# Reworked adaLN setup phase: PE/DVE split of the modulation products, and the order and PSUM placement of the setup transposes and modulation columns

A Trainium2 kernel in raw Bass, reviewed for correctness before it was run.

## The reference

~~~python
import jax, jax.numpy as jnp
from jax import lax
import numpy as np
D_MODEL = 1024
BATCH = 1
SEQ = 1024
DEPTH = 1
CHUNK = 64
D_MIX = D_MODEL
A_DIM = D_MIX // 4
A_HEADS = 4
A_HEAD_DIM = A_DIM // A_HEADS
GMLP_BLOCK = 128
B_HEADS = 4
B_DV = (D_MIX // 2) // B_HEADS
B_DK = B_DV // 2
B_KDIM = B_HEADS * B_DK
B_VDIM = B_HEADS * B_DV
GLA_RANK = 16
GLA_TAU = 16.0
C_DIM = D_MIX - A_DIM - B_VDIM
CONV_WIDTH = 3
P_SIZES = (2 * A_DIM, B_KDIM, B_KDIM, B_VDIM, GLA_RANK, B_VDIM, C_DIM, C_DIM, C_DIM)
P_IN = sum(P_SIZES)
P_SPLITS = tuple(int(s) for s in np.cumsum(P_SIZES)[:-1])
N_EXPERTS = 32
N_GROUPS = 4
EXPERTS_PER_GROUP = N_EXPERTS // N_GROUPS
TOP_K = 2
D_FF_EXPERT = 512
EXPERT_BLOCK = 128
EPS = 1e-6
kernel_name = 'hybrid_gmlp_gla_shortconv_groupmoe_adaln'
def rmsnorm(x, g):
    xf = x.astype(jnp.float32)
    y = xf * lax.rsqrt(jnp.mean(xf * xf, axis=-1, keepdims=True) + EPS)
    return (y * g.astype(jnp.float32)).astype(x.dtype)
def spatial_gating(u, v, ln_g, ln_b, w_s, b_s):
    Bn, T, _ = v.shape
    vf = v.astype(jnp.float32)
    mu = jnp.mean(vf, axis=-1, keepdims=True)
    var = jnp.mean((vf - mu) ** 2, axis=-1, keepdims=True)
    vn = ((vf - mu) * lax.rsqrt(var + EPS) * ln_g.astype(jnp.float32) + ln_b.astype(jnp.float32)).astype(v.dtype)
    vn = vn.reshape(Bn, T // GMLP_BLOCK, GMLP_BLOCK, A_HEADS, A_HEAD_DIM)
    pos_chunk = jnp.arange(GMLP_BLOCK) // CHUNK
    mask = pos_chunk[:, None] >= pos_chunk[None, :]
    w = jnp.where(mask, w_s, 0).astype(vn.dtype)
    sv = jnp.einsum('hts,bnshd->bnthd', w, vn) + b_s.T[:, :, None].astype(vn.dtype)
    return u * sv.reshape(Bn, T, A_DIM)
def gla_chunked(q, k, v, glog):
    Bn, T, H, DK = q.shape
    DV = v.shape[-1]
    nC = T // CHUNK
    qf = q.astype(jnp.float32).reshape(Bn, nC, CHUNK, H, DK)
    kf = k.astype(jnp.float32).reshape(Bn, nC, CHUNK, H, DK)
    vf = v.astype(jnp.float32).reshape(Bn, nC, CHUNK, H, DV)
    b = jnp.cumsum(glog.astype(jnp.float32).reshape(Bn, nC, CHUNK, H, DK), axis=2)
    b_ref = b[:, :, CHUNK // 2:CHUNK // 2 + 1]
    b_last = b[:, :, CHUNK - 1:CHUNK]
    scores = jnp.einsum('bnihk,bnjhk->bnhij', qf * jnp.exp(b - b_ref), kf * jnp.exp(b_ref - b))
    causal = jnp.tril(jnp.ones((CHUNK, CHUNK), dtype=bool))
    scores = jnp.where(causal, scores, 0.0)
    o_intra = jnp.einsum('bnhij,bnjhv->bnihv', scores, vf)
    kv = jnp.einsum('bnjhk,bnjhv->bnhkv', kf * jnp.exp(b_last - b), vf)
    decay = jnp.exp(b_last[:, :, 0])
    def step(S, inp):
        dec, kv_c = inp
        return dec[..., None] * S + kv_c, S
    S0 = jnp.zeros((Bn, H, DK, DV), jnp.float32)
    _, S_prev = lax.scan(step, S0, (decay.transpose(1, 0, 2, 3), kv.transpose(1, 0, 2, 3, 4)))
    S_prev = S_prev.transpose(1, 0, 2, 3, 4)
    o_inter = jnp.einsum('bnihk,bnhkv->bnihv', qf * jnp.exp(b), S_prev)
    return (o_intra + o_inter).reshape(Bn, T, H, DV).astype(q.dtype)
def short_conv_mixer(gate_b, gate_c, xin, conv_w, conv_b):
    T = xin.shape[1]
    z = gate_c * xin
    zp = jnp.pad(z, ((0, 0), (CONV_WIDTH - 1, 0), (0, 0)))
    y = conv_b
    for j in range(CONV_WIDTH):
        y = y + conv_w[j] * zp[:, j:j + T]
    return gate_b * y
def hybrid_mixer(h, w_in, w_out, ln_g, ln_b, w_s, b_s, w_gate, b_gate, gla_g, conv_w, conv_b):
    Bn, T, _ = h.shape
    p = h @ w_in
    a_uv, q, k, v, g_lr, og, cb, cc, cx = jnp.split(p, P_SPLITS, axis=-1)
    u, vv = jnp.split(jax.nn.gelu(a_uv, approximate=False), 2, axis=-1)
    y_a = spatial_gating(u, vv, ln_g, ln_b, w_s, b_s)
    glog = jax.nn.log_sigmoid((g_lr @ w_gate + b_gate).astype(jnp.float32)) / GLA_TAU
    o = gla_chunked(q.reshape(Bn, T, B_HEADS, B_DK) * (B_DK ** -0.5),
                    k.reshape(Bn, T, B_HEADS, B_DK),
                    v.reshape(Bn, T, B_HEADS, B_DV),
                    glog.reshape(Bn, T, B_HEADS, B_DK))
    of = o.astype(jnp.float32)
    on = of * lax.rsqrt(jnp.mean(of * of, axis=-1, keepdims=True) + EPS)
    y_b = (on.reshape(Bn, T, B_VDIM) * gla_g.astype(jnp.float32)).astype(h.dtype) * jax.nn.silu(og)
    y_c = short_conv_mixer(cb, cc, cx, conv_w, conv_b)
    return jnp.concatenate([y_a, y_b, y_c], axis=-1) @ w_out
def moe(h, router_w, router_b, w1, w3, w2):
    Bn, T, D = h.shape
    N = Bn * T
    xt = h.reshape(N, D)
    logits = xt.astype(jnp.float32) @ router_w.astype(jnp.float32) + router_b.astype(jnp.float32)
    probs = jax.nn.softmax(logits, axis=-1)
    pg = probs.reshape(N, N_GROUPS, EXPERTS_PER_GROUP)
    gscore = jnp.sum(lax.top_k(pg, 2)[0], axis=-1)
    gidx = lax.top_k(gscore, 1)[1]
    in_group = jnp.take_along_axis(pg, gidx[:, :, None], axis=1)[:, 0]
    top_p, local = lax.top_k(in_group, TOP_K)
    experts = gidx * EXPERTS_PER_GROUP + local
    weights = top_p / jnp.sum(top_p, axis=-1, keepdims=True)
    A = N * TOP_K
    flat_e = experts.reshape(A)
    order = jnp.argsort(flat_e)
    sorted_e = flat_e[order]
    counts = jnp.bincount(flat_e, length=N_EXPERTS)
    padded = ((counts + EXPERT_BLOCK - 1) // EXPERT_BLOCK) * EXPERT_BLOCK
    pad_end = jnp.cumsum(padded)
    pad_start = pad_end - padded
    start = jnp.cumsum(counts) - counts
    dest = pad_start[sorted_e] + (jnp.arange(A) - start[sorted_e])
    n_blocks = -(-A // EXPERT_BLOCK) + N_EXPERTS
    xs = jnp.zeros((n_blocks * EXPERT_BLOCK, D), h.dtype).at[dest].set(xt[order // TOP_K])
    block_e = jnp.minimum(jnp.searchsorted(pad_end, jnp.arange(n_blocks) * EXPERT_BLOCK, side='right'),
                          N_EXPERTS - 1)
    def expert_block(args):
        xb, e = args
        return (jax.nn.silu(xb @ w1[e]) * (xb @ w3[e])) @ w2[e]
    ys = lax.map(expert_block, (xs.reshape(n_blocks, EXPERT_BLOCK, D), block_e)).reshape(-1, D)
    y_assign = jnp.zeros((A, D), h.dtype).at[order].set(ys[dest]).reshape(N, TOP_K, D)
    out = jnp.einsum('nk,nkd->nd', weights.astype(h.dtype), y_assign)
    return out.reshape(Bn, T, D)
def setup_inputs(seed: int = 0) -> dict:
    key = jax.random.key(seed)
    ks = jax.random.split(key, 24)
    def nrm(k, shape, scale):
        return jax.random.normal(k, shape, jnp.float32) * scale
    return {
        'x': nrm(ks[0], (BATCH, SEQ, D_MODEL), 1.0),
        'c': nrm(ks[1], (BATCH, D_MODEL), 1.0),
        'w_ada': nrm(ks[2], (DEPTH, D_MODEL, 6 * D_MODEL), 0.5 * D_MODEL ** -0.5),
        'b_ada': nrm(ks[3], (DEPTH, 6 * D_MODEL), 0.02),
        'g_norm1': 1.0 + nrm(ks[4], (DEPTH, D_MODEL), 0.02),
        'g_norm2': 1.0 + nrm(ks[5], (DEPTH, D_MODEL), 0.02),
        'w_in': nrm(ks[6], (DEPTH, D_MODEL, P_IN), D_MODEL ** -0.5),
        'w_out': nrm(ks[7], (DEPTH, D_MIX, D_MODEL), D_MIX ** -0.5),
        'gmlp_ln_g': 1.0 + nrm(ks[8], (DEPTH, A_DIM), 0.02),
        'gmlp_ln_b': nrm(ks[9], (DEPTH, A_DIM), 0.02),
        'gmlp_ws': nrm(ks[10], (DEPTH, A_HEADS, GMLP_BLOCK, GMLP_BLOCK), GMLP_BLOCK ** -0.5),
        'gmlp_bs': 1.0 + nrm(ks[11], (DEPTH, A_HEADS, GMLP_BLOCK), 0.02),
        'gla_w_gate': nrm(ks[12], (DEPTH, GLA_RANK, B_KDIM), GLA_RANK ** -0.5),
        'gla_b_gate': nrm(ks[13], (DEPTH, B_KDIM), 0.1),
        'gla_norm_g': 1.0 + nrm(ks[14], (DEPTH, B_VDIM), 0.02),
        'conv_w': nrm(ks[15], (DEPTH, CONV_WIDTH, C_DIM), CONV_WIDTH ** -0.5),
        'conv_b': nrm(ks[16], (DEPTH, C_DIM), 0.02),
        'router_w': nrm(ks[17], (D_MODEL, N_EXPERTS), D_MODEL ** -0.5),
        'router_b': nrm(ks[18], (N_EXPERTS,), 0.01),
        'exp_w1': nrm(ks[19], (DEPTH, N_EXPERTS, D_MODEL, D_FF_EXPERT), D_MODEL ** -0.5),
        'exp_w3': nrm(ks[20], (DEPTH, N_EXPERTS, D_MODEL, D_FF_EXPERT), D_MODEL ** -0.5),
        'exp_w2': nrm(ks[21], (DEPTH, N_EXPERTS, D_FF_EXPERT, D_MODEL), D_FF_EXPERT ** -0.5),
        'g_final': 1.0 + nrm(ks[22], (D_MODEL,), 0.02),
    }
def reference(x, c, w_ada, b_ada, g_norm1, g_norm2, w_in, w_out, gmlp_ln_g, gmlp_ln_b,
              gmlp_ws, gmlp_bs, gla_w_gate, gla_b_gate, gla_norm_g, conv_w, conv_b,
              router_w, router_b, exp_w1, exp_w3, exp_w2, g_final):
    for l in range(DEPTH):
        mod = jax.nn.silu(c) @ w_ada[l] + b_ada[l]
        sh1, sc1, gt1, sh2, sc2, gt2 = jnp.split(mod[:, None, :], 6, axis=-1)
        h = rmsnorm(x, g_norm1[l]) * (1.0 + sc1) + sh1
        x = x + gt1 * hybrid_mixer(h, w_in[l], w_out[l], gmlp_ln_g[l], gmlp_ln_b[l], gmlp_ws[l],
                                   gmlp_bs[l], gla_w_gate[l], gla_b_gate[l], gla_norm_g[l],
                                   conv_w[l], conv_b[l])
        h = rmsnorm(x, g_norm2[l]) * (1.0 + sc2) + sh2
        x = x + gt2 * moe(h, router_w, router_b, exp_w1[l], exp_w3[l], exp_w2[l])
    return rmsnorm(x, g_final)
_drawn_inputs = setup_inputs
def setup_inputs(seed=0):
    import zlib
    import numpy as np
    out = dict(_drawn_inputs(seed))
    spreads = {}
    factors = {'g_norm1': 3.429,
     'gmlp_ln_g': 64.0,
     'gmlp_ln_b': 57.44,
     'gmlp_bs': 29.384,
     'gla_b_gate': 3.314,
     'gla_norm_g': 45.815,
     'conv_b': 38.424,
     'router_b': 24.776,
     'g_final': 7.876,
     'g_norm2': 8.0,
     'router_w': 3.067,
     'exp_w1': 3.167,
     'exp_w3': 2.958,
     'exp_w2': 2.973}
    for name, (base, spread) in spreads.items():
        noise = np.random.default_rng([zlib.crc32(name.encode()), seed]).standard_normal(out[name].shape)
        drawn = base * np.exp(spread * noise) if base else spread * noise
        out[name] = __import__('jax').numpy.asarray(drawn.astype(out[name].dtype))
    for name, factor in factors.items():
        out[name] = (out[name] * factor).astype(out[name].dtype)
    return out
~~~

## The kernel before

This version passed the check below.

Parts that the change does not touch are left out, as marked.

~~~python
from contextlib import ExitStack
import concourse.bass as bass
from concourse import mybir
ALU = mybir.AluOpType
ACT = mybir.ActivationFunctionType
AX = mybir.AxisListType.X
F32 = mybir.dt.float32
I32 = mybir.dt.int32
F32R = mybir.dt.float32r
P = 128
EPS = 1e-6
TAU = 16.0
CHUNK = 64
def build(nc, x, c, w_ada, b_ada, g_norm1, g_norm2, w_in, w_out, gmlp_ln_g, gmlp_ln_b, gmlp_ws, gmlp_bs,
          gla_w_gate, gla_b_gate, gla_norm_g, conv_w, conv_b, router_w, router_b, exp_w1, exp_w3, exp_w2,
          g_final, out, cap=P):
    T, D = x.shape[1], x.shape[2]
    TILES = T // P
    KD = D // P
    PIN = w_in.shape[2]
    RANK, KDIM = gla_w_gate.shape[1], gla_w_gate.shape[2]
    VDIM = gla_norm_g.shape[1]
    ADIM = gmlp_ln_g.shape[1]
    CDIM = conv_b.shape[1]
    AH = gmlp_ws.shape[1]
    HD = ADIM // AH
    BH = 4
    DK, DV = KDIM // BH, VDIM // BH
    PAIRS = BH // 2
    E = exp_w1.shape[1]
    FF = exp_w1.shape[3]
    KF = FF // P
    GROUPS = 4
    PER = E // GROUPS
    OVER = 2 * T // cap - 1
    LISTS = T // cap
    NONE = 4 * T
# ... lines 38 to 42 left out
    x2_dram = nc.dram_tensor("x2_dram", (T, D), F32, kind="Internal").ap()
    xn2_dram = nc.dram_tensor("xn2_dram", (T, D), F32, kind="Internal").ap()
    y_dram = nc.dram_tensor("y_dram", (2 * T, D), F32, kind="Internal").ap()
    list_dram = nc.dram_tensor("list_dram", ((LISTS + 1) * cap * E, 1), I32, kind="Internal").ap()
    with ExitStack() as ctx:
        def sb(name, shape, dt=F32):
            return ctx.enter_context(nc.sbuf_tensor(name, shape, dt))[:]
        def sem(name):
            return ctx.enter_context(nc.semaphore(name))
# ... lines 52 to 57 left out
        mod_col = sb("mod_col", [P, 4, KD])
        scale1, scale2 = sb("scale1", [P, KD]), sb("scale2", [P, KD])
        top_w = sb("top_w", [P, TILES, 2])
        count_f = sb("count_f", [P, E])
# ... lines 62 to 81 left out
        LOW, HIGH = 38912, 10588
        arena = [sb("arena_low", [P, LOW])]
        with nc.sbuf_tensor("arena_high", [P, HIGH], F32) as high:
# ... lines 85 to 87 left out
        class Region:
            def __init__(self, start, part=0):
                self.at, self.part = start, part
            def take(self, *dims):
                n = 1
                for d in dims:
                    n *= d
                assert self.at + n <= (LOW, HIGH, HIGH)[self.part], self.at + n
                v = (split if self.part == 2 else arena[self.part])[:, self.at:self.at + n]
                self.at += n
                if len(dims) == 2:
# ... lines 99 to 102 left out
        R = Region(0)
# ... lines 104 to 112 left out
        chunk_ind = R.take(2)
        wsT = R.take(AH, P)
        bs_col = R.take(AH)
        ln_g, ln_b = R.take(ADIM), R.take(ADIM)
# ... lines 117 to 121 left out
        convw, convb = R.take(3, 2), R.take(2)
        g1c, g2c, c_col = R.take(KD), R.take(KD), R.take(KD)
        rev, revg, eidx = R.take(PER), R.take(GROUPS), R.take(E)
        csil = R.take(KD)
# ... lines 126 to 130 left out
        R = Region(0, 1)
        E1, E2, E3, E4 = (R.take(KDIM) for _ in range(4))
        qeT = R.take(2, P)
        x_in, x_nrm = R.take(D), R.take(D)
        hT, h2T = R.take(KD, P), R.take(KD, P)
        qk_sb = R.take(2 * KDIM)
        q1, k2, k3, qe = E1, E2, E3, E4
        dec = R.take(4)
        v_sb = R.take(VDIM)
        uv = R.take(2 * ADIM)
        og = R.take(VDIM)
        lg1, lg2 = R.take(KDIM), R.take(KDIM)
        ccx_sb, cbg_sb, z_sb = R.take(2 * CDIM), R.take(CDIM + RANK), R.take(CDIM)
        zT = R.take(2, P + 2)
        ya = R.take(ADIM)
        yb, vn = x_nrm2[:, 0:VDIM], x_nrm2[:, VDIM:VDIM + ADIM]
        gT = R.take(P)
        sT = R.take(2, PAIRS, P)
        bn6, mv = R.take(6), R.take(2)
        r_ = {n: R.take(E) for n in ("lg", "e", "p", "c", "oh1", "oh2", "p2", "sel1", "sel2", "m", "run", "a", "t")}
        g_ = {n: R.take(GROUPS) for n in ("m1", "m2", "r", "gs", "sel", "t")}
        K_ALONE, K_AMONG = 3, 1
        wada = [Region(o).take(KD, 512) for o in (wout_at, wout_at + KD * 512)]
        Z = Region(mod_at)
        bada = [Z.take(512) for _ in range(2)]
        mod_acc = [Z.take(512) for _ in range(2)]
        mod_row = Z.take(2, D)
        csil_wide = Region(0, 1).take(KD, P)
        W1 = [Region(win_at["qk"]).take(KD, FF), Region(win_at["uv"]).take(KD, FF)]
        W3 = [Region(win_at["ccx"]).take(KD, FF), Region(win_at["og"]).take(KD, FF)]
        W2 = [Region(win_at["v"]).take(KF, D), Region(wout_at).take(KF, D)]
        M_at = wout_at + KF * D
        M = Region(M_at)
        xg = [M.take(D) for _ in range(4)]
        xT = [M.take(KD, P) for _ in range(2)]
        H = Region(0, 2)
        hT_hi, hT_lo = ([H.take(KF, P) for _ in range(2)] for _ in range(2))
        w2_hi, w2_lo = (H.take(KF, D) for _ in range(2))
        sil, hid = M.take(FF), M.take(FF)
        y_sb = [M.take(D) for _ in range(2)]
        V = Region(win_at["v"])
# ... lines 172 to 176 left out
        F = Region(0)
# ... lines 178 to 183 left out
        bank = [ctx.enter_context(nc.psum_tensor(f"bank{i}", [P, 512], F32)) for i in range(8)]
        S = {}
        for n in ("params_ld", "consts", "wout_ld", "c_ld", "csil_ready", "lists_st", "setup_mm", "scale_ready", "loop_ready",
                  "acc_ready", "mod_mm", "mod_evac",
                  "x_ld", "xr_ld", "xss", "ms1", "rs1", "xn_ready", "x_tr", "hT_act", "hT_dve",
                  "qk_mm", "ccx_mm", "cbg_mm", "v_mm", "uv_mm", "og_mm",
                  "g_tr", "gT_ready", "z_mm", "absz", "lnz", "L_ready", "qk_ready", "ccx_ready", "cbg_ready",
# ... lines 191 to 222 left out
        w2_v = exp_w2[0].rearrange("e (p k) f -> e p (k f)", k=KF)
        flat = lambda v: v.rearrange("p k f -> p (k f)")
        def one(v, i):
            return v[i] if isinstance(i, int) else v[bass.ds(i, 1)].rearrange("a p n -> (a p) n")
        def column(v, i):
            return v[:, i:i + 1] if isinstance(i, int) else v[:, bass.ds(i, 1)]
        def tiles(eng, body):
            body(0)
            with eng.Fori(1, TILES - 2) as t:
                body(t)
            body(TILES - 2)
# ... lines 234 to 239 left out
        PARAMS = 14
        MOD = 6 * D // 512
        FIRST = 4
        among = {"qk": 4, "cbg": 5, "v": 6, "uv": 7}
        AMONG = 8
        @block.sync
        def _(sp):
            with nc.allow_non_contiguous_dma(reason="small parameter vectors"):
                sp.dma_start(c_col, c.rearrange("a (p k) -> p (a k)", k=KD)).then_inc(S["c_ld"], 16)
                sp.dma_start(g1c, g_norm1.rearrange("a (p k) -> p (a k)", k=KD)).then_inc(S["c_ld"], 16)
                def ada(n, h):
                    wait(sp, S["mod_mm"], n - 1)
# ... lines 252 to 272 left out
                ):
                    sp.dma_start(dst, src).then_inc(S["params_ld"], 16)
            for n in range(2, FIRST):
                ada(n, n % 2)
# ... lines 277 to 280 left out
            for name, n, parts in groups:
                at_ = 0
                for part in parts:
                    size = RANK if part == "g" else n - RANK * (len(parts) - 1)
                    sp.dma_start(win[name][:, :, at_:at_ + size],
                                 win_v[:, :, col[part]:col[part] + size]).then_inc(win_ld[name], 16)
                    at_ += size
                if name in among:
                    ada(among[name], among[name] % 2)
            with sp.Fori(AMONG // 2, MOD // 2) as i:
                for h in range(2):
                    ada(2 * i + h, h)
            sp.wait_ge(S["mod_mm"], MOD)
            sp.dma_start(wout, wout_v).then_inc(S["wout_ld"], 16)
            sp.wait_ge(S["loop_ready"], 1)
# ... lines 296 to 357 left out
        def _(gp):
# ... lines 359 to 378 left out
            C = CHUNK
# ... lines 380 to 389 left out
            gp.tensor_tensor(tri_ref, tri, tri_ref, ALU.subtract).then_inc(S["consts"], 1)
            def rsqrt(dst, src, n, ready, value, done):
                gp.wait_ge(ready, value)
                gp.tensor_tensor(dst, src, half.to_broadcast([P, n]) if n > 1 else half, ALU.pow).then_inc(done, 1)
            def enlist(t):
                for k in range(2):
                    wait(gp, S[f"list_sc{k}"], 16 * t)
                gp.tensor_copy(aid_now, aid[:, t, :] if isinstance(t, int) else
                               aid[:, bass.ds(t, 1), :].rearrange("p a b -> p (a b)")).then_inc(S["aid_ready"], 1)
                gp.wait_ge(S["aid_ready"], t + 1)
# ... lines 400 to 448 left out
            for e in range(1, 4):
                step(e, e, e // 2)
            with gp.Fori(1, E // 4 - 1) as i:
                for j in range(4):
                    step(4 * i + j, j, 2 * i + j // 2)
            for e in range(E - 4, E + 2):
                step(e, e % 4, e // 2)
            most = gp.value_load(count_i[0:1, 0:1], min_val=0, max_val=T)
            with gp.If(most > cap):
                gp.iota(bidx.rearrange("p a b -> p (a b)"), pattern=[[1, OVER], [0, E]], base=0, channel_multiplier=0,
                        allow_small_or_imprecise_dtypes=True)
                gp.iota(nb, pattern=[[1, OVER]], base=0, channel_multiplier=0,
                        allow_small_or_imprecise_dtypes=True).then_inc(S["ov_iota"], 1)
                gp.wait_ge(S["ov_table"], 1)
                for h in range(2):
                    gp.wait_ge(scat[h], 16 * E // 2)
                with gp.Fori(0, OVER) as b:
                    at_ = gp.value_load(table[0:1, 1, bass.ds(b, 1)], min_val=0, max_val=(LISTS + 1) * E - 1)
                    gp.tensor_copy(gather_idx[:, 0:1], slots_tok.rearrange("p a b -> p (a b)")[:, bass.ds(at_, 1)]).then_inc(S["gidx"], 1)
                    gp.tensor_copy(scatter_idx[:, 0:1], slots.rearrange("p a b -> p (a b)")[:, bass.ds(at_, 1)]).then_inc(S["sidx"], 1)
                    gp.wait_ge(S["gidx"], E + b + 1)
                    gp.wait_ge(S["sidx"], E + b + 1)
                    gp.sem_inc(S["gp_passed"], 1)
                    gp.indirect_dma_start(out=xg[0], out_offset=None, in_=xn2_dram,
                                          in_offset=bass.IndirectOffsetOnAxis(ap=gather_idx[:, 0:1], axis=0),
                                          bounds_check=T - 1, oob_is_err=False).then_inc(S["ov_gather"], 16)
                    gp.wait_ge(S["ov_ysb"], b + 1)
                    gp.sem_inc(S["gp_passed"], 1)
                    gp.indirect_dma_start(out=y_dram, out_offset=bass.IndirectOffsetOnAxis(ap=scatter_idx[:, 0:1], axis=0),
                                          in_=y_sb[0], in_offset=None, bounds_check=2 * T - 1,
                                          oob_is_err=False).then_inc(S["ov_sc"], 16)
                    gp.wait_ge(S["ov_gather"], 16 * b + 16)
                    gp.wait_ge(S["ov_sc"], 16 * b + 16)
            for t in range(TILES):
                rsqrt(rsf[:, t:t + 1], msf[:, t:t + 1], 1, S["fin_ms"], t + 1, S["fin_rs"])
        @block.tensor
        def _(pe):
            pe.wait_ge(S["consts"], 2)
            pe.wait_ge(S["csil_ready"], 2)
            def mod_product(n, h, round_, k_pe=K_AMONG):
                pe.wait_ge(wada_ld[h], 32 * round_ + 32)
                wait(pe, S["mod_evac"], n - 1)
                for k in range(k_pe):
                    pe.matmul(bank[2 + h][:], csil_wide[:, k, :], wada[h][:, k, :], start=(k == 0), stop=False)
                pe.wait_ge(S["acc_ready"], n + 1)
                pe.matmul(bank[2 + h][:], ones, mod_acc[h], start=False, stop=True).then_inc(S["mod_mm"], 1)
            def mod_columns(at_):
                for n in range(2):
                    row = mod_row[0:1, n, :].rearrange("p (m k) -> p k m", k=KD)
                    for k in range(KD):
                        c_ = at_ + n * KD + k
                        mm = pe.matmul(bank[2][:, c_:c_ + 1], row[:, k, :], ones[0:1, 0:1], start=True, stop=True)
                mm.then_inc(S["setup_mm"], 1)
            for n in range(FIRST):
                mod_product(n, n % 2, n // 2, K_ALONE)
            def rows(out_, name, n, done):
                for k in range(KD):
                    mm = pe.matmul(out_, hT[:, k, :], win[name][:, k, :], start=(k == 0), stop=(k == KD - 1))
                mm.then_inc(done, 1)
            def transpose8(src, done):
                cols = src.rearrange("p (m k) -> p k m", k=KD)
                for k in range(KD):
                    mm = pe.transpose(bank[k // 4][:, (k % 4) * P:(k % 4 + 1) * P], cols[:, k, :], ident)
                mm.then_inc(done, 1)
            def gates(t):
                pe.wait_ge(S["L_ready"], t + 1)
                wait(pe, S["x2_ready"], t)
                pe.matmul(bank[2][:, 0:KDIM], tri, lg1, start=True, stop=True)
                pe.matmul(bank[2][:, KDIM:2 * KDIM], tri_ref, lg1, start=True, stop=True)
                pe.matmul(bank[3][:, 0:KDIM], tri_last, lg1, start=True, stop=True)
                for p in range(PAIRS):
                    mm = pe.matmul(bank[3][:, KDIM + 2 * p:KDIM + 2 * p + 2], lg1[:, p * P:(p + 1) * P], chunk_ind,
                                   start=True, stop=True)
                mm.then_inc(S["D_mm"], 1)
            def low_rank_turn(t):
                pe.wait_ge(S["cbg_ready"], t + 1)
                pe.transpose(bank[6][0:RANK, 0:P], cbg_sb[:, CDIM:], ident).then_inc(S["g_tr"], 1)
            def low_rank(t):
                pe.wait_ge(S["gT_ready"], t + 1)
                pe.matmul(bank[6][:, 0:KDIM], gT[0:RANK, :], wgate[0:RANK, :], start=True, stop=False)
                pe.matmul(bank[6][:, 0:KDIM], ones[0:1, :], bgate[0:1, :], start=False, stop=True).then_inc(S["z_mm"], 1)
            def router(t):
                pe.wait_ge(S["h2_act"], t + 1)
                pe.wait_ge(S["h2_dve"], t + 1)
                wait(pe, S["pos_read"], t)
                for k in range(KD):
                    mm = pe.matmul(bank[5][:, 0:E], h2T[:, k, :], rw[:, k, :], start=(k == 0), stop=(k == KD - 1))
                mm.then_inc(S["r_mm"], 1)
            def places(t):
                pe.wait_ge(S["m_ready"], t + 1)
                pe.matmul(bank[5][:, 0:E], strict, r_["m"], start=True, stop=False)
                pe.matmul(bank[5][:, 0:E], ones, r_["run"], start=False, stop=True).then_inc(S["pos_mm"], 1)
            pe.wait_ge(S["xn_ready"], 1)
            transpose8(x_nrm, S["x_tr"])
            pe.wait_ge(S["mod_evac"], FIRST)
            mod_columns(0)
            pe.wait_ge(S["hT_act"], 1)
            pe.wait_ge(S["hT_dve"], 1)
            pe.wait_ge(win_ld["qk"], 16)
            rows(bank[7][:], "qk", 2 * KDIM, S["qk_mm"])
            mod_product(4, 0, 2)
            pe.wait_ge(win_ld["ccx"], 16)
            rows(bank[4][:], "ccx", 2 * CDIM, S["ccx_mm"])
            pe.wait_ge(win_ld["cbg"], 32)
            pe.wait_ge(S["qk_ready"], 1)
            rows(bank[7][:, 0:CDIM + RANK], "cbg", CDIM + RANK, S["cbg_mm"])
            pe.wait_ge(S["params_ld"], 16 * PARAMS)
            mod_product(5, 1, 2)
            low_rank_turn(0)
            low_rank(0)
            pe.wait_ge(win_ld["v"], 16)
            pe.wait_ge(S["cbg_ready"], 1)
            rows(bank[7][:], "v", VDIM, S["v_mm"])
            mod_product(6, 0, 3)
            pe.wait_ge(win_ld["uv"], 16)
            rows(bank[5][:], "uv", 2 * ADIM, S["uv_mm"])
            mod_product(7, 1, 3)
            pe.wait_ge(win_ld["og"], 16)
            pe.wait_ge(S["v_ready"], 1)
            rows(bank[7][:], "og", VDIM, S["og_mm"])
            with pe.Fori(AMONG // 2, MOD // 2) as i:
                for h in range(2):
                    mod_product(2 * i + h, h, i)
            pe.wait_ge(S["mod_evac"], MOD)
            pe.wait_ge(S["params_ld"], 16 * PARAMS)
            for h in range(AH):
                mm = pe.transpose(bank[3][:, h * P:(h + 1) * P], wsT[:, h, :], ident)
            mm.then_inc(S["setup_mm"], 1)
            mod_columns(2 * KD)
            pe.wait_ge(S["loop_ready"], 1)
            def tile(t):
                nxt = before(t, TILES - 1)
                gates(t)
                if nxt:
                    pe.wait_ge(S["xn_ready"], t + 2)
                    wait(pe, S["h2_act"], t)
                    wait(pe, S["h2_dve"], t)
                    transpose8(x_nrm, S["x_tr"])
                pe.wait_ge(S["z_ready"], t + 1)
                pe.wait_ge(S["cbg_ready"], t + 1)
                wait(pe, S["yb_ready"], t)
                for j in range(2):
                    pe.transpose(bank[4][:, j * P:(j + 1) * P], z_sb[:, j * P:(j + 1) * P], ident)
                for j in range(2):
                    mm = pe.transpose(bank[4][:, (2 + j) * P:(3 + j) * P], cbg_sb[:, j * P:(j + 1) * P], ident)
                mm.then_inc(S["z_tr"], 1)
                if after(t, 0):
                    pe.wait_ge(S["uv_ready"], t + 1)
                    router(t - 1)
                if nxt:
                    pe.wait_ge(S["hT_act"], t + 2)
                    pe.wait_ge(S["hT_dve"], t + 2)
                    pe.wait_ge(S["og_ready"], t + 1)
                    rows(bank[7][:], "qk", 2 * KDIM, S["qk_mm"])
# ... lines 603 to 605 left out
                for j in range(2):
                    pe.transpose(bank[0][:, j * P:(j + 1) * P], q1[:, j * P:(j + 1) * P], ident)
                    pe.transpose(bank[0][:, (2 + j) * P:(3 + j) * P], k2[:, j * P:(j + 1) * P], ident)
                    mm = pe.transpose(bank[1][:, j * P:(j + 1) * P], qe[:, j * P:(j + 1) * P], ident)
                mm.then_inc(S["qk_tr"], 1)
                for ch in range(2):
                    r = slice(ch * CHUNK, (ch + 1) * CHUNK)
                    for p in range(PAIRS):
                        mm = pe.matmul(bank[2 + ch][:, p * 2 * DV:(p + 1) * 2 * DV], k3[r, p * P:(p + 1) * P],
                                       v_sb[r, p * 2 * DV:(p + 1) * 2 * DV], start=True, stop=True)
                mm.then_inc(S["kv_mm"], 1)
                if nxt:
# ... lines 618 to 620 left out
                for hh in range(2):
                    r = slice(hh * DK, (hh + 1) * DK)
                    for p in range(PAIRS):
                        mm = pe.matmul(bank[hh][:, p * P:(p + 1) * P], qkT[r, 2 + p, :], qkT[r, p, :],
                                       start=True, stop=True)
                mm.then_inc(S["sc_mm"], 1)
                pe.wait_ge(S["vn_ready"], t + 1)
                wait(pe, S["lg_read"], t)
                for h in range(AH):
                    mm = pe.matmul(bank[5][:, h * HD:(h + 1) * HD], wsT[:, h, :], vn[:, h * HD:(h + 1) * HD],
                                   start=True, stop=True)
                mm.then_inc(S["sv_mm"], 1)
                if nxt:
# ... lines 634 to 638 left out
                for p in range(PAIRS):
                    cols = slice(p * 2 * DV, (p + 1) * 2 * DV)
                    for ch in range(2):
                        r = slice(ch * CHUNK, (ch + 1) * CHUNK)
                        pe.matmul(bank[4][r, cols], qeT[:, p, r], state[ch][:, p, :], start=True, stop=False,
                                  skip_group_check=True)
                    for hh in range(2):
                        h = 2 * p + hh
                        mm = pe.matmul(bank[4][:, h * DV:(h + 1) * DV], sT[:, hh, p, :], v_sb[:, h * DV:(h + 1) * DV],
                                       start=False, stop=True, skip_group_check=True)
                mm.then_inc(S["o_mm"], 1)
                if nxt:
# ... lines 651 to 653 left out
                for j in range(2):
                    pe.transpose(bank[0][:, j * P:(j + 1) * P], ya[:, j * P:(j + 1) * P], ident)
                pe.wait_ge(S["yb_ready"], t + 1)
                for j in range(4):
                    mm = pe.transpose(bank[j // 2][:, (2 * (j < 2) + j % 2) * P:(2 * (j < 2) + j % 2 + 1) * P],
                                      yb[:, j * P:(j + 1) * P], ident)
                mm.then_inc(S["y_tr"], 1)
                if nxt:
# ... lines 662 to 687 left out
            pe.wait_ge(S["pos_read"], TILES)
            pe.matmul(bank[5][:, 0:E], ones, r_["run"], start=True, stop=True).then_inc(S["cnt_mm"], 1)
            def x_turn(buf, ready, n, done):
                pe.wait_ge(ready, n)
# ... lines 692 to 765 left out
        def _(act):
            act.wait_ge(S["c_ld"], 32)
            act.activation(csil, c_col, ACT.Silu).then_inc(S["csil_ready"], 1)
            def norm_in(t):
                act.wait_ge(S["x_ld"], 16 * t + 16)
                act.activation(h2T.rearrange("p a b -> p (a b)"), x_in, ACT.Square, accum_out=ss1)
                act.drain().then_inc(S["xss"], 1)
            def hT_half(dst, scale, shift, n, ready, done):
                act.wait_ge(ready, n)
                for k in range(4):
                    ins = act.activation(dst[:, k, :], bank[0][:, k * P:(k + 1) * P], ACT.Identity,
                                         scale=scale[:, k:k + 1], bias=mod_col[:, shift, k:k + 1])
                ins.then_inc(done, 1)
            def copy(dst, src, ready, n, done):
                act.wait_ge(ready, n)
                act.copy(dst, src).then_inc(done, 1)
            def mod_out(n):
                piece, cols = n // 2, slice(n % 2 * 512, n % 2 * 512 + 512)
# ... lines 784 to 786 left out
                else:
                    ins = act.copy(mod_row[0:1, piece % 3, cols], bank[2 + n % 2][0:1, :])
                ins.then_inc(S["mod_evac"], 1)
            def copy_qk(t):
                wait(act, S["prods"], t)
# ... lines 792 to 826 left out
            def tile(t):
# ... lines 828 to 876 left out
                if nxt:
                    act.wait_ge(S["og_mm"], t + 2)
                    act.activation(og, bank[7][:], ACT.Silu).then_inc(S["og_ready"], 1)
                hT_half(h2T, scale2, 2, t + 1, S["x2_tr"], S["h2_act"])
            tiles(act, tile)
            softmax_exp(TILES - 1)
            def x_evac(h, e):
                act.wait_ge(S["xt_tr"], e + 1)
                for k in range(4):
                    ins = act.activation(xT[h][:, k, :], bank[0][:, k * P:(k + 1) * P], ACT.Identity,
                                         scale=scale2[:, k:k + 1], bias=mod_col[:, 2, k:k + 1])
                ins.then_inc(S["xT_act"], 1)
            def expert(e, h):
# ... lines 890 to 904 left out
            for e in range(2):
                expert(e, e)
                w2_high(e, 0, e)
            with act.Fori(1, E // 2 - 1) as i:
                for h in range(2):
                    expert(2 * i + h, h)
# ... lines 911 to 914 left out
            most = act.value_load(count_i[0:1, 0:1], min_val=0, max_val=T)
            with act.If(most > cap):
                act.wait_ge(S["y_mm"], E)
                with act.Fori(0, OVER) as b:
                    act.wait_ge(S["ov_tr"], b + 1)
                    for k in range(KD):
                        ins = act.activation(xT[0][:, k, :], bank[k // 4][:, (k % 4) * P:(k % 4 + 1) * P], ACT.Identity,
                                             scale=scale2[:, k:k + 1], bias=mod_col[:, 2, k:k + 1])
                    ins.then_inc(S["ov_xT"], 1)
                    act.wait_ge(S["ov_h"], b + 1)
# ... lines 925 to 932 left out
                act.activation(sq_junk, acc[:, t, :], ACT.Square, accum_out=ssf[:, t:t + 1])
                act.drain().then_inc(S["fin_ss"], 1)
                if t:
                    store(t - 1)
            store(TILES - 1)
        @block.vector
        def _(dve):
            TT, TS, STT = dve.tensor_tensor, dve.tensor_scalar, dve.scalar_tensor_tensor
            for s in range(2):
                dve.memset(state[s].rearrange("p a b -> p (a b)"), 0.0)
            dve.memset(zT.rearrange("p a b -> p (a b)"), 0.0)
            dve.memset(sT.rearrange("p a b c -> p (a b c)"), 0.0)
            dve.memset(r_["run"], 0.0)
            dve.wait_ge(S["csil_ready"], 1)
            for k in range(KD):
                dve.tensor_copy(csil_wide[:, k, :], csil[:, k:k + 1].to_broadcast([P, P]))
            dve.drain().then_inc(S["csil_ready"], 1)
            def mod_sums(n):
                h, k_pe = n % 2, K_ALONE if n < FIRST else K_AMONG
                dve.wait_ge(wada_ld[h], 32 * (n // 2) + 32)
                wait(dve, S["mod_mm"], n - 1)
                TS(mod_acc[h], wada[h][:, k_pe, :], csil[:, k_pe:k_pe + 1], None, ALU.mult)
                for k in range(k_pe + 1, KD):
                    dve.drain()
                    STT(mod_acc[h], wada[h][:, k, :], csil[:, k:k + 1], mod_acc[h], ALU.mult, ALU.add)
                dve.drain()
                TT(mod_acc[h][0:1, :], mod_acc[h][0:1, :], bada[h][0:1, :], ALU.add).then_inc(S["acc_ready"], 1)
            def mean_sq(src, dst, n, done):
                TS(dst, src, 1.0 / n, EPS, ALU.mult, ALU.add).then_inc(done, 1)
            def norm_in(t):
                dve.wait_ge(S["xss"], t + 1)
                mean_sq(ss1, ms1, D, S["ms1"])
                dve.wait_ge(S["rs1"], t + 1)
                wait(dve, S["x_tr"], t)
                TS(x_nrm, x_in, rs1, None, ALU.mult).then_inc(S["xn_ready"], 1)
            def hT_half(dst, scale, shift, n, ready, done):
                dve.wait_ge(ready, n)
                for k in range(4, 8):
                    ins = TS(dst[:, k, :], bank[1][:, (k - 4) * P:(k - 3) * P], scale[:, k:k + 1],
                             mod_col[:, shift, k:k + 1], ALU.mult, ALU.add)
                ins.then_inc(done, 1)
            def conv_product(t):
                dve.wait_ge(S["ccx_ready"], t + 1)
                TT(z_sb, ccx_sb[:, 0:CDIM], ccx_sb[:, CDIM:], ALU.mult).then_inc(S["z_ready"], 1)
            def gate_log(t):
# ... lines 978 to 982 left out
                TT(lg1, lg1, lg2, ALU.subtract).then_inc(S["L_ready"], 1)
            by_group = lambda v: v.rearrange("p (g i) -> p g i", g=GROUPS)
            wide = lambda v: v.unsqueeze(2).to_broadcast([P, GROUPS, PER])
            rev_b = rev.unsqueeze(1).to_broadcast([P, GROUPS, PER])
            def first_max(src, best, onehot):
                dve.tensor_reduce(g_[best], by_group(r_[src]), AX, ALU.max)
                dve.drain()
                TT(by_group(r_["c"]), by_group(r_[src]), wide(g_[best]), ALU.is_equal)
                dve.drain()
                TT(by_group(r_["c"]), by_group(r_["c"]), rev_b, ALU.mult)
# ... lines 993 to 1001 left out
            def choose(t):
# ... lines 1003 to 1027 left out
                TT(r_["m"], r_["sel1"], r_["sel2"], ALU.add).then_inc(S["m_ready"], 1)
                dve.tensor_tensor_reduce(out=g_["t"], in0=g_["m1"], in1=g_["sel"], scale=1.0, scalar=0.0, op0=ALU.mult,
                                         op1=ALU.add, accum_out=top2[:, 0:1])
                dve.tensor_tensor_reduce(out=g_["r"], in0=g_["m2"], in1=g_["sel"], scale=1.0, scalar=0.0, op0=ALU.mult,
                                         op1=ALU.add, accum_out=top2[:, 1:2])
                dve.drain()
                TT(w_sum, top2[:, 0:1], top2[:, 1:2], ALU.add)
                dve.drain()
                dve.reciprocal(w_rec, w_sum)
                dve.drain()
                TS(top_w[:, t, :] if isinstance(t, int) else top_w[:, bass.ds(t, 1), :].rearrange("p a b -> p (a b)"),
                   top2, w_rec, None, ALU.mult)
            def place(t):
                dve.wait_ge(S["pos_mm"], t + 1)
                STT(r_["a"], bank[5][:, 0:E], float(E), eidx, ALU.mult, ALU.add)
                dve.drain().then_inc(S["pos_read"], 1)
                TT(r_["run"], r_["run"], r_["m"], ALU.add).then_inc(S["run_ready"], 1)
                for k in range(2):
                    dve.tensor_tensor_reduce(out=r_["t"], in0=r_["a"], in1=r_[f"sel{k + 1}"], scale=1.0, scalar=0.0,
                                             op0=ALU.mult, op1=ALU.add, accum_out=idx_f[:, k:k + 1])
                    dve.drain()
                for k in range(2):
                    wait(dve, S[f"list_sc{k}"], 16 * t)
                dve.tensor_copy(idx_now, idx_f).then_inc(S["idx_ready"], 1)
            def columns(part, scale, gain):
                dve.tensor_copy(mod_col[:, 2 * part:2 * part + 2, :].rearrange("p a b -> p (a b)"),
                                bank[2][:, 2 * part * KD:(2 * part + 2) * KD])
                dve.drain()
                STT(scale, mod_col[:, 2 * part + 1, :], 1.0, gain, ALU.add, ALU.mult)
            mod_sums(0)
            norm_in(0)
            for n in range(1, FIRST):
                mod_sums(n)
            dve.wait_ge(S["setup_mm"], 1)
            dve.wait_ge(S["c_ld"], 32)
            columns(0, scale1, g1c)
            dve.drain().then_inc(S["scale_ready"], 1)
            hT_half(hT, scale1, 0, 1, S["x_tr"], S["hT_dve"])
            norm_in(1)
            mod_sums(4)
            conv_product(0)
            mod_sums(5)
            gate_log(0)
            for n in range(6, MOD):
                mod_sums(n)
            dve.wait_ge(S["mod_evac"], MOD)
            dve.wait_ge(S["setup_mm"], 2)
            dve.tensor_copy(wsT.rearrange("p a b -> p (a b)"), bank[3][:])
            dve.drain()
            dve.memset(wsT[CHUNK:P, :, 0:CHUNK], 0.0)
            dve.wait_ge(S["setup_mm"], 3)
            dve.wait_ge(S["params_ld"], 16 * PARAMS)
            columns(1, scale2, g2c)
            dve.drain().then_inc(S["loop_ready"], 1)
            def tile(t):
                nxt = before(t, TILES - 1)
                dve.wait_ge(S["uv_ready"], t + 1)
                dve.bn_stats(bn6, uv[:, ADIM:])
                dve.drain()
                dve.bn_aggr(mv, bn6)
                dve.drain()
                TS(bn_v, mv[:, 1:2], EPS, None, ALU.add).then_inc(S["bn"], 1)
                if nxt:
                    hT_half(hT, scale1, 0, t + 2, S["x_tr"], S["hT_dve"])
                dve.wait_ge(S["bnr"], t + 1)
                wait(dve, S["x2_st"], 32 * t)
                wait(dve, S["x2_tr"], t)
                TS(vn, uv[:, ADIM:], mv[:, 0:1], bn_r, ALU.subtract, ALU.mult).then_inc(S["vn0"], 1)
                dve.wait_ge(S["exps"], t + 1)
                STT(q1, qk_sb[:, 0:KDIM], DK ** -0.5, E1, ALU.mult, ALU.mult)
                TT(k2, qk_sb[:, KDIM:], E2, ALU.mult)
# ... lines 1099 to 1114 left out
                dve.drain().then_inc(S["conv_done"], 1)
                def step(src, dst, ch):
                    for p in range(PAIRS):
                        for hh in range(2):
                            r = slice(hh * DK, (hh + 1) * DK)
                            cols = slice(hh * DV, (hh + 1) * DV)
                            STT(dst[r, p, cols], src[r, p, cols], dec[r, 2 * p + ch:2 * p + ch + 1],
                                bank[2 + ch][r, p * 2 * DV + hh * DV:p * 2 * DV + (hh + 1) * DV], ALU.mult, ALU.add)
                dve.wait_ge(S["kv_mm"], t + 1)
# ... lines 1124 to 1136 left out
                for h in range(AH):
                    c_ = slice(h * HD, (h + 1) * HD)
                    STT(ya[:, c_], bank[5][:, c_], bs_col[:, h:h + 1], uv[:, c_], ALU.add, ALU.mult)
                dve.drain().then_inc(S["ya_ready"], 1)
                dve.wait_ge(S["o_mm"], t + 1)
# ... lines 1142 to 1146 left out
                for h in range(BH):
                    c_ = slice(h * DV, (h + 1) * DV)
                    STT(yb[:, c_], bank[4][:, c_], ors[:, h:h + 1], gla_g[:, c_], ALU.mult, ALU.mult)
                dve.drain()
                TT(yb, yb, og, ALU.mult).then_inc(S["yb_ready"], 1)
# ... lines 1152 to 1165 left out
                if after(t, 0):
                    place(t - 1)
                hT_half(h2T, scale2, 2, t + 1, S["x2_tr"], S["h2_dve"])
            tiles(dve, tile)
            logits(TILES - 1)
# ... lines 1171 to 1293 left out
_INS = ['x', 'c', 'w_ada', 'b_ada', 'g_norm1', 'g_norm2', 'w_in', 'w_out', 'gmlp_ln_g', 'gmlp_ln_b', 'gmlp_ws', 'gmlp_bs',
        'gla_w_gate', 'gla_b_gate', 'gla_norm_g', 'conv_w', 'conv_b', 'router_w', 'router_b', 'exp_w1', 'exp_w3', 'exp_w2',
        'g_final']
_OUTS = [((1, 1024, 1024), 'float32')]
def kernel(**inputs):
# ... lines 1299 to 1304 left out
    for name in _INS:
        a = _np.ascontiguousarray(inputs[name])
        arrays[f"in_{name}_dram"] = a
        args.append(nc.dram_tensor(f"in_{name}_dram", a.shape, _mybir.dt.from_np(a.dtype), kind="ExternalInput").ap())
    for i, (shape, dtype) in enumerate(_OUTS):
        dt = _mybir.dt.from_np(_np.dtype(dtype))
        args.append(nc.dram_tensor(f"out_{i}_dram", shape, dt, kind="ExternalOutput").ap())
# ... lines 1312 to 1316 left out
~~~

## The change

The change shortens the setup before the token loop. The modulation products split their K slices between the tensor and vector engines per step through `k_of_step`, and the tensor engine's loop over the last steps is unrolled. The gMLP weight transposes and the second set of modulation columns move to banks 0 and 1, which are idle by then. Both can therefore be issued ahead of the last modulation product instead of waiting for every evacuation.

~~~diff
--- before.py
+++ after.py
@@ -148,9 +148,9 @@
         sT = R.take(2, PAIRS, P)
         bn6, mv = R.take(6), R.take(2)
         r_ = {n: R.take(E) for n in ("lg", "e", "p", "c", "oh1", "oh2", "p2", "sel1", "sel2", "m", "run", "a", "t")}
         g_ = {n: R.take(GROUPS) for n in ("m1", "m2", "r", "gs", "sel", "t")}
-        K_ALONE, K_AMONG = 3, 1
+        k_of_step = lambda n: 1 if 4 <= n < 8 else 2
         wada = [Region(o).take(KD, 512) for o in (wout_at, wout_at + KD * 512)]
         Z = Region(mod_at)
         bada = [Z.take(512) for _ in range(2)]
         mod_acc = [Z.take(512) for _ in range(2)]
@@ -484,24 +484,25 @@
         @block.tensor
         def _(pe):
             pe.wait_ge(S["consts"], 2)
             pe.wait_ge(S["csil_ready"], 2)
-            def mod_product(n, h, round_, k_pe=K_AMONG):
+            def mod_product(n):
+                h, round_ = n % 2, n // 2
                 pe.wait_ge(wada_ld[h], 32 * round_ + 32)
                 wait(pe, S["mod_evac"], n - 1)
-                for k in range(k_pe):
+                for k in range(k_of_step(n)):
                     pe.matmul(bank[2 + h][:], csil_wide[:, k, :], wada[h][:, k, :], start=(k == 0), stop=False)
                 pe.wait_ge(S["acc_ready"], n + 1)
                 pe.matmul(bank[2 + h][:], ones, mod_acc[h], start=False, stop=True).then_inc(S["mod_mm"], 1)
-            def mod_columns(at_):
+            def mod_columns(out_):
                 for n in range(2):
                     row = mod_row[0:1, n, :].rearrange("p (m k) -> p k m", k=KD)
                     for k in range(KD):
-                        c_ = at_ + n * KD + k
-                        mm = pe.matmul(bank[2][:, c_:c_ + 1], row[:, k, :], ones[0:1, 0:1], start=True, stop=True)
+                        c_ = n * KD + k
+                        mm = pe.matmul(out_[:, c_:c_ + 1], row[:, k, :], ones[0:1, 0:1], start=True, stop=True)
                 mm.then_inc(S["setup_mm"], 1)
             for n in range(FIRST):
-                mod_product(n, n % 2, n // 2, K_ALONE)
+                mod_product(n)
             def rows(out_, name, n, done):
                 for k in range(KD):
                     mm = pe.matmul(out_, hT[:, k, :], win[name][:, k, :], start=(k == 0), stop=(k == KD - 1))
                 mm.then_inc(done, 1)
@@ -540,42 +541,45 @@
                 pe.matmul(bank[5][:, 0:E], ones, r_["run"], start=False, stop=True).then_inc(S["pos_mm"], 1)
             pe.wait_ge(S["xn_ready"], 1)
             transpose8(x_nrm, S["x_tr"])
             pe.wait_ge(S["mod_evac"], FIRST)
-            mod_columns(0)
+            mod_columns(bank[2])
             pe.wait_ge(S["hT_act"], 1)
             pe.wait_ge(S["hT_dve"], 1)
             pe.wait_ge(win_ld["qk"], 16)
             rows(bank[7][:], "qk", 2 * KDIM, S["qk_mm"])
-            mod_product(4, 0, 2)
+            mod_product(4)
             pe.wait_ge(win_ld["ccx"], 16)
             rows(bank[4][:], "ccx", 2 * CDIM, S["ccx_mm"])
             pe.wait_ge(win_ld["cbg"], 32)
             pe.wait_ge(S["qk_ready"], 1)
             rows(bank[7][:, 0:CDIM + RANK], "cbg", CDIM + RANK, S["cbg_mm"])
             pe.wait_ge(S["params_ld"], 16 * PARAMS)
-            mod_product(5, 1, 2)
+            mod_product(5)
             low_rank_turn(0)
             low_rank(0)
             pe.wait_ge(win_ld["v"], 16)
             pe.wait_ge(S["cbg_ready"], 1)
             rows(bank[7][:], "v", VDIM, S["v_mm"])
-            mod_product(6, 0, 3)
+            mod_product(6)
             pe.wait_ge(win_ld["uv"], 16)
             rows(bank[5][:], "uv", 2 * ADIM, S["uv_mm"])
-            mod_product(7, 1, 3)
+            mod_product(7)
             pe.wait_ge(win_ld["og"], 16)
             pe.wait_ge(S["v_ready"], 1)
             rows(bank[7][:], "og", VDIM, S["og_mm"])
-            with pe.Fori(AMONG // 2, MOD // 2) as i:
-                for h in range(2):
-                    mod_product(2 * i + h, h, i)
-            pe.wait_ge(S["mod_evac"], MOD)
+            for n in range(AMONG, MOD - 1):
+                mod_product(n)
+            pe.wait_ge(S["hT_act"], 1)
+            pe.wait_ge(S["hT_dve"], 1)
             pe.wait_ge(S["params_ld"], 16 * PARAMS)
             for h in range(AH):
-                mm = pe.transpose(bank[3][:, h * P:(h + 1) * P], wsT[:, h, :], ident)
+                mm = pe.transpose(bank[0][:, h * P:(h + 1) * P], wsT[:, h, :], ident)
             mm.then_inc(S["setup_mm"], 1)
-            mod_columns(2 * KD)
+            pe.wait_ge(S["mod_evac"], 10)
+            mod_columns(bank[1])
+            mod_product(MOD - 1)
+            pe.wait_ge(S["mod_evac"], MOD)
             pe.wait_ge(S["loop_ready"], 1)
             def tile(t):
                 nxt = before(t, TILES - 1)
                 gates(t)
@@ -947,9 +951,9 @@
             for k in range(KD):
                 dve.tensor_copy(csil_wide[:, k, :], csil[:, k:k + 1].to_broadcast([P, P]))
             dve.drain().then_inc(S["csil_ready"], 1)
             def mod_sums(n):
-                h, k_pe = n % 2, K_ALONE if n < FIRST else K_AMONG
+                h, k_pe = n % 2, k_of_step(n)
                 dve.wait_ge(wada_ld[h], 32 * (n // 2) + 32)
                 wait(dve, S["mod_mm"], n - 1)
                 TS(mod_acc[h], wada[h][:, k_pe, :], csil[:, k_pe:k_pe + 1], None, ALU.mult)
                 for k in range(k_pe + 1, KD):
@@ -1048,20 +1052,19 @@
                     dve.drain()
                 for k in range(2):
                     wait(dve, S[f"list_sc{k}"], 16 * t)
                 dve.tensor_copy(idx_now, idx_f).then_inc(S["idx_ready"], 1)
-            def columns(part, scale, gain):
-                dve.tensor_copy(mod_col[:, 2 * part:2 * part + 2, :].rearrange("p a b -> p (a b)"),
-                                bank[2][:, 2 * part * KD:(2 * part + 2) * KD])
+            def columns(src, part, scale, gain):
+                dve.tensor_copy(mod_col[:, 2 * part:2 * part + 2, :].rearrange("p a b -> p (a b)"), src[:, 0:2 * KD])
                 dve.drain()
                 STT(scale, mod_col[:, 2 * part + 1, :], 1.0, gain, ALU.add, ALU.mult)
             mod_sums(0)
             norm_in(0)
             for n in range(1, FIRST):
                 mod_sums(n)
             dve.wait_ge(S["setup_mm"], 1)
             dve.wait_ge(S["c_ld"], 32)
-            columns(0, scale1, g1c)
+            columns(bank[2], 0, scale1, g1c)
             dve.drain().then_inc(S["scale_ready"], 1)
             hT_half(hT, scale1, 0, 1, S["x_tr"], S["hT_dve"])
             norm_in(1)
             mod_sums(4)
@@ -1076,9 +1079,9 @@
             dve.drain()
             dve.memset(wsT[CHUNK:P, :, 0:CHUNK], 0.0)
             dve.wait_ge(S["setup_mm"], 3)
             dve.wait_ge(S["params_ld"], 16 * PARAMS)
-            columns(1, scale2, g2c)
+            columns(bank[1], 1, scale2, g2c)
             dve.drain().then_inc(S["loop_ready"], 1)
             def tile(t):
                 nxt = before(t, TILES - 1)
                 dve.wait_ge(S["uv_ready"], t + 1)
~~~

## The check

The check is the build for the chip, then a run in the instruction-level simulator with its race detector on. The run must end, and the outputs must be finite and agree with the reference within bounds. The ways it can end:

A. it passes
B. a data race: two accesses to the same memory (SBUF, PSUM or DRAM) that nothing orders, a PSUM bank conflict among them
C. a semaphore race: a wait that different increments can meet, or an increment or clear that is not ordered with a wait and can change what the wait sees
D. deadlock or hang: instructions wait on each other for ever, whether the build finds the cycle, the simulator stops, or the run times out
E. NaN or inf turns up in an output or on the way
F. wrong values: finite, but they differ from the reference by more than the check allows
G. a read of memory that was never written or still holds another tile's data, or an access out of bounds
H. the build refuses the kernel: no space, an operand or instruction that the hardware rules do not allow, or a check of the builder such as low-precision accumulation
I. the chip stops the program with an error

## The review, before the run

Numbers: MOD = 6·1024/512 = 12, FIRST = 4, AMONG = 8, KD = 8. Product n lands in `bank[2 + n % 2]`, so step 10 uses bank 2 and step 11 uses bank 3.

**Moved transposes and their consumer (least trusted).** The tensor engine now writes the four `wsT` transposes into `bank[0][:, h * P:(h + 1) * P]`. The reader is the vector engine, after `dve.wait_ge(S["mod_evac"], MOD)` and `dve.wait_ge(S["setup_mm"], 2)`. Its line is `dve.tensor_copy(wsT.rearrange("p a b -> p (a b)"), bank[3][:])`. The last vector hunk starts at the `dve.drain()` just after this line, and no hunk touches it, so it still reads bank 3.

The last write to bank 3 at that moment is `mod_product(MOD - 1)`. `mod_evac` ≥ 12 proves that this product has finished and been read by ACT. Its stationary operands are `csil_wide` (csil broadcast along columns) and `ones`, so all 128 rows hold the same 512 values: the second half of gt2.

`wsT[s, h, t]` therefore becomes a gt2 value that does not depend on s. The transposed weights in bank 0 are never read, and `transpose8` overwrites them in tile 0.

The size is not small. gt2 entries have a standard deviation near 0.3. `vn` is about 64 because of the `gmlp_ln_g` factor. The wrong sum over 128 rows is of order 0.3·64·√128 ≈ 200, against a correct value of order 64. The error enters `ya` in every tile, then the residual and the routing. Everything stays finite: bank 3 is fully written, and the later norms and softmax are bounded.

**Is that read ordered?** Yes. The write to bank 3 precedes `mod_mm` 12, then `mod_evac` 12, then the copy. The next write to bank 3 is in `gates(0)`, behind `loop_ready`, which the vector engine raises after the copy. The detector has no unordered pair here, so the fault shows only in values.

**Banks 0 and 1.** Their earlier readers are the two `hT_half` calls. The tensor engine waits for `hT_act` ≥ 1 and `hT_dve` ≥ 1 before writing. `columns(bank[1], 1, scale2, g2c)` reads bank 1 after `setup_mm` ≥ 3, and the next writer follows `loop_ready`. Safe.

**`setup_mm` counts.** The tensor engine alone raises it: 1 for the first columns, 2 for the transposes, 3 for the second columns. The waits for 1, 2 and 3 match. Safe.

**`mod_evac` ≥ 10 before the second columns.** Pieces 3 and 4 (sh2, sc2) are steps 6 to 9, so ten evacuations cover `mod_row` rows 0 and 1. Steps 10 and 11 are gt2, and `mod_row` has only two rows, so they go elsewhere. ACT may still read bank 2 for step 10 while the columns go to bank 1, which is a different bank. Safe.

**K split.** Both engines use `k_of_step(n)`: 2, then 1 for steps 4 to 7, then 2. PE takes k < k_pe and the vector engine takes the rest, so all eight slices are counted once. `csil_wide` overlays E1 to E4, which are next written in tile 0 after `gates(0)`. Slice 1 is still intact at steps 8 to 11.

**Progress.** `mod_product(11)` needs its `wada` load, which waits for `mod_mm` ≥ 10, and `acc_ready` ≥ 12. `mod_sums(11)` also waits for `mod_mm` ≥ 10. Product 9 is issued before the new wait for `mod_evac` ≥ 10, and product 10 needs only `mod_evac` ≥ 9. Nothing before `mod_evac` 12 depends on the vector engine's copy. No cycle.

**In place on `wsT`.** The transposes read `wsT` after `params_ld`, and the vector engine overwrites it after `setup_mm` ≥ 2. Safe.

**PSUM flags.** Each column product is a single start/stop matmul. As the Trainium skill's PSUM page says, such a start clears written-bits over the bank but not data, so earlier columns survive.

**Build.** Shapes match: `out_[:, c_:c_ + 1]` and `src[:, 0:2 * KD]` cover 16 columns. No visible use of `K_ALONE` or `K_AMONG` remains.

Chances: A 2%, B 2%, C 1%, D 1%, E 1%, F 91%, G 1%, H 1%, I 0%.

Forecast: F

## The result

The version gave wrong values.

~~~text
output 0 (1, 1024, 1024): relative error 1.389e+00 (under 2e-2 is asked for); farthest at (0, 978, 148): 65.02620697021484 for -56.86995315551758
~~~

## The repair

A later version passed the same check. Against the failing version:

~~~diff
--- before.py
+++ after.py
@@ -143,19 +143,19 @@
         ccx_sb, cbg_sb, z_sb = R.take(2 * CDIM), R.take(CDIM + RANK), R.take(CDIM)
         zT = R.take(2, P + 2)
         ya = R.take(ADIM)
         yb, vn = x_nrm2[:, 0:VDIM], x_nrm2[:, VDIM:VDIM + ADIM]
         gT = R.take(P)
         sT = R.take(2, PAIRS, P)
         bn6, mv = R.take(6), R.take(2)
         r_ = {n: R.take(E) for n in ("lg", "e", "p", "c", "oh1", "oh2", "p2", "sel1", "sel2", "m", "run", "a", "t")}
         g_ = {n: R.take(GROUPS) for n in ("m1", "m2", "r", "gs", "sel", "t")}
-        k_of_step = lambda n: 1 if 4 <= n < 8 else 2
+        k_of_step = lambda n: 1 if 4 <= n < 8 else 3
         wada = [Region(o).take(KD, 512) for o in (wout_at, wout_at + KD * 512)]
         Z = Region(mod_at)
         bada = [Z.take(512) for _ in range(2)]
         mod_acc = [Z.take(512) for _ in range(2)]
         mod_row = Z.take(2, D)
         csil_wide = Region(0, 1).take(KD, P)
         W1 = [Region(win_at["qk"]).take(KD, FF), Region(win_at["uv"]).take(KD, FF)]
         W3 = [Region(win_at["ccx"]).take(KD, FF), Region(win_at["og"]).take(KD, FF)]
         W2 = [Region(win_at["v"]).take(KF, D), Region(wout_at).take(KF, D)]
@@ -561,29 +561,30 @@
             pe.wait_ge(S["cbg_ready"], 1)
             rows(bank[7][:], "v", VDIM, S["v_mm"])
             mod_product(6)
             pe.wait_ge(win_ld["uv"], 16)
             rows(bank[5][:], "uv", 2 * ADIM, S["uv_mm"])
             mod_product(7)
             pe.wait_ge(win_ld["og"], 16)
             pe.wait_ge(S["v_ready"], 1)
             rows(bank[7][:], "og", VDIM, S["og_mm"])
-            for n in range(AMONG, MOD - 1):
+            for n in range(AMONG, MOD - 2):
                 mod_product(n)
             pe.wait_ge(S["hT_act"], 1)
             pe.wait_ge(S["hT_dve"], 1)
             pe.wait_ge(S["params_ld"], 16 * PARAMS)
             for h in range(AH):
                 mm = pe.transpose(bank[0][:, h * P:(h + 1) * P], wsT[:, h, :], ident)
             mm.then_inc(S["setup_mm"], 1)
             pe.wait_ge(S["mod_evac"], 10)
             mod_columns(bank[1])
-            mod_product(MOD - 1)
+            for n in range(MOD - 2, MOD):
+                mod_product(n)
             pe.wait_ge(S["mod_evac"], MOD)
             pe.wait_ge(S["loop_ready"], 1)
             def tile(t):
                 nxt = before(t, TILES - 1)
                 gates(t)
                 if nxt:
                     pe.wait_ge(S["xn_ready"], t + 2)
                     wait(pe, S["h2_act"], t)
                     wait(pe, S["h2_dve"], t)
@@ -1067,21 +1068,20 @@
             dve.drain().then_inc(S["scale_ready"], 1)
             hT_half(hT, scale1, 0, 1, S["x_tr"], S["hT_dve"])
             norm_in(1)
             mod_sums(4)
             conv_product(0)
             mod_sums(5)
             gate_log(0)
             for n in range(6, MOD):
                 mod_sums(n)
-            dve.wait_ge(S["mod_evac"], MOD)
             dve.wait_ge(S["setup_mm"], 2)
-            dve.tensor_copy(wsT.rearrange("p a b -> p (a b)"), bank[3][:])
+            dve.tensor_copy(wsT.rearrange("p a b -> p (a b)"), bank[0][:])
             dve.drain()
             dve.memset(wsT[CHUNK:P, :, 0:CHUNK], 0.0)
             dve.wait_ge(S["setup_mm"], 3)
             dve.wait_ge(S["params_ld"], 16 * PARAMS)
             columns(bank[1], 1, scale2, g2c)
             dve.drain().then_inc(S["loop_ready"], 1)
             def tile(t):
                 nxt = before(t, TILES - 1)
                 dve.wait_ge(S["uv_ready"], t + 1)
~~~

## Which parts matter

Each of these was run through the same check:

- only the part of the repair at lines 152 to 152 (from `k_of_step = lambda n: 1 if 4 <= n < 8 else 2`) of the failing version: gave wrong values, as before
- only the part of the repair at lines 570 to 570 (from `for n in range(AMONG, MOD - 1):`) of the failing version: deadlocked ("DeadlockException: Deadlock detected! / simulate(): machine quiescent with 12 timeline(s) still parked — deadlock: /   core 0 I-130: parked on SemWait { wait: SyncWait { sync_type: semaphore, id: 110, ant_name: Some("mod_mm"), wait_mode: sem_ge_imm, wait_value: Some(12), wait_reg: None }, receive_overhead_ns: 0 }")
- only the part of the repair at lines 580 to 580 (from `mod_product(MOD - 1)`) of the failing version: failed with a data race ("PsumBankConflict: PSUM bank conflict (core 0): PE WRITE(bank2) and the earlier Activation READ(bank2) both use PSUM bank 2, partitions 0-31, and nothing orders them: the earlier instruction is Activation instruction #27 and engine PE is only synchronized with Activation instructions through #26. Two engines may not access one 2048-byte PSUM bank within the same 32-partition quadrant at the same time, reads included and whether or not their bytes overlap (here partitions 0-127 on Activation and 0-127 on PE): the bank is one single-ported RAM per partition")
- only the part of the repair at lines 1076 to 1078 (from `dve.wait_ge(S["mod_evac"], MOD)`) of the failing version: passed the check

## Why

**The fault.** The change moved a write and left its reader behind. The tensor engine now transposes the gMLP weights into `bank[0]`, with `pe.transpose(bank[0][:, h * P:(h + 1) * P], wsT[:, h, :], ident)`. The vector engine still fetches them with `dve.tensor_copy(wsT.rearrange("p a b -> p (a b)"), bank[3][:])`.

**What bank 3 holds.** MOD is 12, and product n writes `bank[2 + h][:]` with h = n % 2. `mod_product(MOD - 1)` is step 11, so it writes bank 3. The tensor engine issues it after the transposes and after `mod_columns(bank[1])`.

The vector engine waits for `S["mod_evac"]` to reach 12 before the copy. It therefore always reads the finished product of step 11. That product is the second half of gt2, repeated on all 128 rows, because `csil_wide` repeats csil along its columns and `ones` does the same for the sum.

The memset then zeroes `wsT[CHUNK:P, :, 0:CHUNK]`. The rest of `wsT` holds gt2 values that do not depend on the row. The real transposes in bank 0 are never read.

**Why it shows as wrong values.** The read is ordered by `mod_evac` and covers written memory, so neither a race nor an unwritten read is reported. The spatial gating product uses the false weights in every tile. The error passes into `ya`, the residual, the routing and the output. The result is finite, with relative error 1.389e+00 against 2e-2.

**What cures it.** The part at lines 1076 to 1078 passes alone. It changes `bank[3][:]` to `bank[0][:]` and drops `dve.wait_ge(S["mod_evac"], MOD)`. The new address is the cure, since the copy now reads what the transposes wrote, behind `S["setup_mm"]` ≥ 2.

The dropped wait is no longer needed to order a bank 3 read, and the tensor engine still waits for `mod_evac` 12 itself. No run separates the two edits. By the code, the new address with the old wait kept should also pass (not run): product 11 needs nothing that the vector engine does after `mod_sums(11)`.

**What has nothing to do with it.**
- Line 152, 3 slices in place of 2, gave wrong values as before. Both engines take the count from `k_of_step`, so either number covers all eight slices.
- Lines 570 and 580 are two halves of one reordering, which moves step 10 behind the columns. The passing part leaves both out, so neither is needed.

**The halves alone.**
- Line 570 alone issues products 8 and 9, then the transposes, the columns and product 11. Product 10 is missing, so `mod_mm` stops at 11. The parked wait asks for 12, as `sp.wait_ge(S["mod_mm"], MOD)` does. No instruction left in the program can raise it. The message does not name the engine.
- Line 580 alone issues product 10 twice. The second one writes bank 2. By then the tensor engine has waited for `mod_evac` 10 at most, and the evacuation of the first product 10 is the eleventh. That fits the reported bank 2 conflict with Activation instruction #27.

**Not settled.** The message gives one element and one relative error. It does not show how much comes directly from the gating and how much from tokens sent to other experts.

## On a chip

A chip would compute the same wrong result, with nothing to flag it: the copy is ordered after the product of step 11 and reads valid data from the wrong bank. This rests on the kernel's code; no chip run is shown.

## The review in hindsight

The review named the cause and the letter. The step that decided it was following the moved transposes to their consumer. It saw that the last vector hunk starts at the `dve.drain()` after the copy and that "no hunk touches it, so it still reads bank 3". It then asked what bank 3 holds at that moment and which semaphore orders the read, which separated wrong values from a race.

Its arguments on the K split and on the bank 2 evacuation agree with the runs of parts.

One detail is loose. It says that "`wsT[s, h, t]` therefore becomes a gt2 value that does not depend on s". The following memset zeroes s ≥ 64 for t < 64, so for those t the sum runs over 64 rows, not 128. The estimate shrinks by about √2 there and the forecast stands.

## What to carry to other kernels

When a change moves a result to another PSUM bank, list every reader of that result and check that each moved with it, unchanged lines just outside a hunk included. A correctly ordered read of the wrong bank raises no race report, so also ask what the old bank holds at the read. When steps move from one loop to another, count each step's issues: in the runs above a missing product deadlocked, and a doubled one wrote a bank with nothing ordering it after an evacuation's read.
